# A change to a kernel

A Trainium2 kernel in raw Bass for eight cores. Each change is traced through the code before it is run; then its result is given, and at the end why.

## The inputs

From the reference program:

~~~python
D_MODEL = 1024
BATCH = 32
SEQ = 256
DEPTH = 1
DEC_BATCH = 4
DEC_SEQ = 1024
GRID_W = 64
CHUNK = 128
N_RET_HEADS = 4
RET_DK = D_MODEL // 8
RET_DV = D_MODEL // 4
RET_QK = N_RET_HEADS * RET_DK
RET_V = N_RET_HEADS * RET_DV
N_SG_GROUPS = 4
SG_WIDTH = D_MODEL
SG_GROUP = SG_WIDTH // N_SG_GROUPS
D_FF = ((8 * D_MODEL // 3 + 127) // 128) * 128
N_MOD = 9
ROPE_THETA = 10000.0
EPS = 1e-6
IN_SIZES = (RET_QK, RET_QK, RET_V, RET_V, SG_WIDTH, SG_WIDTH, 2 * D_MODEL)
IN_WIDTH = sum(IN_SIZES)
IN_SPLITS = tuple(int(s) for s in np.cumsum(IN_SIZES)[:-1])
def setup_inputs(seed: int = 0) -> dict:
    key = jax.random.key(seed)
    ks = jax.random.split(key, 24)
    nrm = lambda k, s, sc=1.0: jax.random.normal(k, s, jnp.float32) * sc
    D = D_MODEL
    base_logit = jnp.log(2.0 ** (5.0 + jnp.arange(N_RET_HEADS, dtype=jnp.float32)) - 1.0)
    return {
        "x_prompt": nrm(ks[0], (BATCH, SEQ, D)),
        "x_sample": nrm(ks[1], (DEC_BATCH, DEC_SEQ, D)),
        "state_ret_fwd": nrm(ks[2], (DEC_BATCH, DEPTH, N_RET_HEADS, RET_DK, RET_DV), 0.3),
        "state_ret_bwd": nrm(ks[3], (DEC_BATCH, DEPTH, N_RET_HEADS, RET_DK, RET_DV), 0.3),
        "c": nrm(ks[4], (DEC_BATCH, D)),
        "c_ctx": nrm(ks[5], (D,)),
        "w_ada": nrm(ks[6], (DEPTH, D, N_MOD * D), 0.3 * D ** -0.5),
        "b_ada": nrm(ks[7], (DEPTH, N_MOD * D), 0.1),
        "g_norm": 1.0 + nrm(ks[8], (DEPTH, 6, D), 0.1),
        "w_ffn1_in": nrm(ks[9], (DEPTH, D, 2 * D_FF), D ** -0.5),
        "w_ffn1_out": nrm(ks[10], (DEPTH, D_FF, D), D_FF ** -0.5),
        "w_in": nrm(ks[11], (DEPTH, D, IN_WIDTH), D ** -0.5),
        "ret_decay_logit": base_logit[None, None, :] + nrm(ks[12], (DEPTH, 2, N_RET_HEADS), 0.1),
        "g_ret": 1.0 + nrm(ks[13], (DEPTH, RET_V), 0.1),
        "w_ret_br": nrm(ks[14], (DEPTH, RET_V, D), RET_V ** -0.5),
        "g_sg": 1.0 + nrm(ks[15], (DEPTH, SG_WIDTH), 0.1),
        "b_sg": nrm(ks[16], (DEPTH, SG_WIDTH), 0.02),
        "w_sp": nrm(ks[17], (DEPTH, N_SG_GROUPS, CHUNK, CHUNK), CHUNK ** -0.5),
        "b_sp": 1.0 + nrm(ks[18], (DEPTH, N_SG_GROUPS, CHUNK), 0.1),
        "w_sg_br": nrm(ks[19], (DEPTH, SG_WIDTH, D), SG_WIDTH ** -0.5),
        "w_out": nrm(ks[20], (DEPTH, D, D), D ** -0.5),
        "w_ffn2_in": nrm(ks[21], (DEPTH, D, 2 * D_FF), D ** -0.5),
        "w_ffn2_out": nrm(ks[22], (DEPTH, D_FF, D), D_FF ** -0.5),
    }
~~~

## The kernel

This version passes the check below. Parts that the changes do not touch are left out, as marked.

~~~python
import numpy as np
from contextlib import ExitStack
import concourse.bass as bass
import concourse.mybir as mybir
from concourse.bass_utils import run_bass_kernel_spmd
F32 = mybir.dt.float32
BF16 = mybir.dt.bfloat16
AF = mybir.ActivationFunctionType
ALU = mybir.AluOpType
D = 1024
DFF = 2816
NTOK = 1536
EPS = 1e-6
NSLOT = 12
# ... lines 15 to 23 left out
    for L in (0, 2):
# ... lines 25 to 27 left out
    for nm in ("v", "g", "vs"):
# ... lines 29 to 41 left out
    def up(self, sem, *names, step=1):
        self.count[sem] = self.count.get(sem, 0) + step
        for name in names:
            self.value[name] = (sem, self.count[sem])
        return self.sems.get(sem), step
    def need(self, eng, *names):
        out = []
        for name in names:
            if name in self.value:
                sem, v = self.value[name]
                if v > self.passed.get((eng, sem), 0):
                    self.passed[(eng, sem)] = v
                    out.append((self.sems.get(sem), v))
        return out
# ... lines 56 to 65 left out
        self.frees = {}
    def take(self, group, *frees):
        b = self.i % self.n
        self.i += 1
        before = self.frees.get(b, ())
        self.frees[b] = frees
        self.place[group] = b
        return b, before
    def take2(self, group, *frees):
        self.i += self.i % 2
        b = self.i % self.n
        self.i += 2
        before = self.frees.get(b, ()) + self.frees.get(b + 1, ())
        self.frees[b] = self.frees[b + 1] = frees
        self.place[group] = b
        return b, before
    def give(self, b, n, group, *frees):
        before = ()
        for i in range(b, b + n):
            before += self.frees.get(i, ())
            self.frees[i] = frees
        self.place[group] = b
        return b, before
    def at(self, group):
        return self.place.get(group, 0)
class Slots:
    def __init__(self):
        self.num = {}
        self.stage = 0
        self.freed = {}
    def at(self, name):
        return self.num.setdefault(name, len(self.num))
    def free(self, name):
        self.freed[name] = self.stage
# ... lines 100 to 104 left out
FILL = {8: ((0, 1), (1, 1)), 9: ((2, 0),), 10: ((2, 1),), 11: ((3, 0),), 12: ((3, 1),)}
def order(on):
# ... lines 107 to 133 stand in the diff
            on("sq", 0, i + 1)
        if i == 11:
            on("ada", 2)
# ... lines 137 to 164 left out
    on("y3", 0, 3)
    on("post", 0, 10)
# ... lines 167 to 191 stand in the diff
    for G in range(2):
        first, last = chunks(G)[0], chunks(G)[-1]
# ... lines 194 to 250 left out
        if G == 0:
            for c in range(8):
# ... lines 253 to 257 left out
                if c >= 3:
                    on("T", 2, c - 3)
                if c in (2, 6):
# ... lines 261 to 267 stand in the diff
            on("UB", 11)
# ... lines 269 to 278 stand in the diff
            on("W", 1, 8 + j)
        if 2 <= j < 6:
# ... lines 281 to 297 left out
def build_program():
# ... lines 299 to 312 left out
    st_out = dram("st_out", [3, 2, 2, 128, 1024], kind="ExternalOutput")
    xs = dram("xs", [NTOK, D], kind="Internal")
    rows_s = dram("rows_s", [9, 2, D], kind="Internal")
    es = ExitStack()
    with es:
        def sb(name, shape, dt=F32):
            return es.enter_context(nc.sbuf_tensor("sb_" + name, shape, dt))
        U = sb("U", [128, 35840], BF16)
        Wt = [sb(f"W{i}", [128, 2048], BF16) for i in range(NSLOT)]
        hT = sb("hT", [128, 8, NTOK], BF16)
        xb = sb("xb", [128, 4, 1024])
        RA = sb("RA", [128, 1024])
        RB = sb("RB", [128, 1024])
        RG = sb("RG", [128, 1024])
        t1 = sb("t1", [128, 1024])
        xn = sb("xn", [128, 2, 1024], BF16)
        junk = sb("junk", [128, 1024], BF16)
        tmp3 = sb("tmp3", [128, 3, 512])
        SS = [sb("Sa", [128, 1024]), sb("Sb", [128, 1024])]
        Sfbf = sb("Sfbf", [128, 1024], BF16)
        MT = sb("MT", [128, 512])
        C = sb("C", [128, 8, 128])
        qdec = sb("qdec", [128, 2, 512], BF16)
        wspT = sb("wspT", [128, 4, 128], BF16)
        identB = sb("identB", [128, 128], BF16)
        cT32 = sb("cT32", [128, 8, 32], BF16)
# ... lines 339 to 342 left out
        rst = sb("rst", [128, 72])
# ... lines 344 to 347 left out
        xst = U[:, 11264:35840].bitcast(F32).rearrange("p (c d) -> p c d", d=1024)
# ... lines 349 to 358 left out
        cT128 = U[:, 6176:7200].rearrange("p (k r) -> p k r", r=128)
        onesf = setf[0:1, 3600:3728]
# ... lines 361 to 366 stand in the diff
        def Sb_(c):
            o = 8192 + c * 1024 if c < 8 else 20480 + (c - 8) * 1024
# ... lines 369 to 374 left out
        rgT_ = [U[:, 16384:24576].rearrange("p (e t) -> p e t", t=1024), U[:, 12288:16384].rearrange("p (e t) -> p e t", t=512)]
        su_ = [U[:, 8192:16384].rearrange("p (e t) -> p e t", t=1024), U[:, 24576:28672].rearrange("p (e t) -> p e t", t=512)]
        ypre_ = [U[:, 0:8192].rearrange("p (e t) -> p e t", t=1024), U[:, 20480:24576].rearrange("p (e t) -> p e t", t=512)]
        sgl = U[:, 28672:30720].bitcast(F32)
        rg = U[:, 30720:31744]
# ... lines 380 to 382 left out
        VS = lambda G, i: (sgl, r_t)[i] if G else xb[:, i, :]
# ... lines 384 to 394 left out
        ps = es.enter_context(nc.psum_tensor("ps", [128, 8, 512], F32))
        def pair(b):
            return ps[:, b:b + 2, :]
        def two(ap):
            return ap.rearrange("p (a q) -> p a q", q=512)
# ... lines 400 to 424 left out
        def n_b(c_):
            return 7 - c_ if c_ < 8 else 27 - c_
# ... lines 427 to 443 stand in the diff
                ins = pe.matmul(out, lhsT=lhsT, rhs=rhs, start=start, stop=stop)
                if names:
                    ins.then_inc(*m.up("pe_sum", *names))
# ... lines 447 to 453 stand in the diff
            def toks(group, b, before, wname, cidx, last, inform):
                t_ = slice(cidx * 128, (cidx + 1) * 128)
                for k in range(8):
                    nm = wname + (k // 4,)
                    w = W(nm)
                    for x in m.need("pe", *before, ("w", nm), ("hT", 1, cidx)):
                        pe.wait_ge(*x)
                    names = [slots.free(nm)] if last and k % 4 == 3 else []
                    if k == 7 and inform:
# ... lines 463 to 504 stand in the diff
                    for q in range(4):
                        nm = ("ada", r, q)
# ... lines 507 to 513 left out
            def T(L, cidx):
                group = ("T_ps", L, cidx)
                b, before = banks.give(banks.at(("T_ps", 1, 5)), 1, group, ("hT", 1, 7)) if (L, cidx) == (1, 7) else banks.take(group, ("hT", L, cidx))
                out = ps[:, b, :].bitcast(BF16)
                src = xn[:, (L * 12 + cidx) % 2, :]
                for k in range(8):
                    for w in m.need("pe", *before, ("xn", L, cidx), ("identB",)):
                        pe.wait_ge(*w)
                    ins = pe.transpose(out=out[:, k * 128:(k + 1) * 128], in_=src[:, k * 128:(k + 1) * 128], identity=identB[:])
# ... lines 523 to 529 stand in the diff
                fill = early and (t == 1 or j > 1) and t < 2
                at, before = banks.give(2, 1, a, ("silu", L, j, t)) if fill else banks.take(a, ("silu", L, j, t))
# ... lines 532 to 534 left out
            def y_mm(L, cidx, kk, half, b, before, last):
                nm = ("w2", L, kk // 2)
# ... lines 537 to 612 left out
            def rgT(G, cidx):
                b, before = banks.give(7, 1, ("rgT_ps", cidx), ("rgT", cidx))
                out = ps[:, b, :].bitcast(BF16)
                for e in range(8):
                    for w in m.need("pe", *before, ("rg", cidx)):
                        pe.wait_ge(*w)
                    ins = pe.transpose(out=out[:, e * 128:(e + 1) * 128], in_=rg[:, e * 128:(e + 1) * 128], identity=identB[:])
                ins.then_inc(*m.up("pe_sum", ("rgT_ps", cidx)))
            def vs(G, cidx):
                toks2(("vs_ps", cidx), ("vs", G), cidx, cidx == chunks(G)[-1], ("gvs", cidx), at={8: 2, 9: 4}.get(cidx, None if G else 4))
# ... lines 623 to 629 stand in the diff
                    for w in m.need("pe", *before, ("vn", cidx), ("wspT",)):
                        pe.wait_ge(*w)
                    mm(ps[:, b, i * 128:(i + 1) * 128], vn_(cidx)[:, e * 128:(e + 1) * 128], wspT[:, e // 2, :], True, True, *([("sp_ps", e, t)] if i == 3 else []))
            def gates(G, e, t):
                last = t == tiles(G)[-1]
# ... lines 635 to 647 stand in the diff
                for kk in range(8):
                    nm = ("wo", G, kk // 2)
                    for half in range(2):
# ... lines 651 to 653 left out
                        names = [slots.free(nm)] if last and kk % 2 and half else []
                        if kk == 7 and half:
# ... lines 656 to 662 stand in the diff
                    steps[name](*args)
            slots.stage = 0
            order(on)
        def act_prog(a):
            junk_by = [("wspT",)]
            def setup():
                for w in m.need("act", ("ld_small",)):
# ... lines 670 to 689 stand in the diff
                for w in m.need("act", ("lg",), ("cc0",), ("karg",), ("ld_tab",)):
                    a.wait_ge(*w)
                a.activation(out=cc[:, 8:16], in_=lg, func=AF.Exp, scale=128.0).then_inc(*m.up("act_tile", ("cc8",)))
                a.activation(out=kd[:], in_=karg, func=AF.Exp).then_inc(*m.up("act_tile", ("kd",)))
                for h in range(4):
                    hs = slice(h * 128, (h + 1) * 128)
# ... lines 696 to 701 stand in the diff
                for w in m.need("act", ("ld_xst", cidx) if L == 0 else ("x", L - 1, cidx), junk_by[0]):
                    a.wait_ge(*w)
                a.activation(out=junk[:], in_=x, func=AF.Square, scale=1.0 / 32, accum_out=ssq[:, n:n + 1]).then_inc(*m.up("act_tile", ("pre_ssq", L, cidx)))
                junk_by[0] = ("pre_ssq", L, cidx)
            def T(L, cidx):
                t = cidx // 4
                frees = [("b_ps", 0, 21, t)] if L == 1 else [("gs_ps", 7, t)] if L == 2 else []
# ... lines 709 to 711 left out
                a.activation(out=hT[:, :, cidx * 128:(cidx + 1) * 128], in_=src.rearrange("p (k q) -> p k q", q=128), func=AF.Copy).then_inc(*m.up("act_tile", ("hT", L, cidx)))
# ... lines 713 to 720 left out
                    ins.then_inc(*m.up("act_tile", ("post_ssq", L, cidx)))
# ... lines 722 to 724 left out
                a.activation(out=two(junk[:]), in_=pair(b), func=AF.Square, scale=1.0 / 32, accum_out=ssq[:, n:n + 1]).then_inc(*m.up("act_tile", ("post_ssq", L, cidx)))
# ... lines 726 to 731 left out
            def K(G, cidx):
                frees = [("y_ps", 0, 11)] if G == 0 else [("ret_ps", 7, 1)]
                for w in m.need("act", ("v_ps", cidx), *frees):
                    a.wait_ge(*w)
                a.activation(out=two(v_(cidx)), in_=pair(banks.at(("v_ps", cidx))), func=AF.Copy).then_inc(*m.up("act_tile", ("v", cidx)))
            def store(n):
                done, where = (("Sb", 7 - n), (0, 1)) if n < 8 else (("Sf", n - 8), (0, 0)) if n < 16 else (("Sb", 27 - n), (0, 1)) if n < 20 else (("Sf", n - 12), (0, 0))
# ... lines 739 to 745 stand in the diff
                    store(n - 1)
# ... lines 747 to 750 left out
                a.activation(out=Sb_(cidx), in_=S_in(n), func=AF.Identity, scale=cc[:, ct:ct + 1]).then_inc(*m.up("act_tile", ("Sbbf", cidx)))
            def kq(G, cidx):
# ... lines 753 to 764 left out
                a.activation(out=Sfbf[:], in_=S_in(n), func=AF.Identity, scale=cc[:, ct:ct + 1]).then_inc(*m.up("act_tile", ("Sfbf", cidx)))
# ... lines 766 to 772 left out
                ins.then_inc(*m.up("act_tile", ("normed", cidx)))
# ... lines 774 to 777 left out
                a.activation(out=rgT_[G][:, :, tok(G, cidx)], in_=src.rearrange("p (e q) -> p e q", q=128), func=AF.Copy).then_inc(*m.up("act_tile", ("rgT", cidx)))
            def g(G, cidx):
                free = {0: ("y_ps", 0, 11), 1: ("st_x", 11), 8: ("vn", 6), 9: ("st_x", 19)}.get(cidx, ("rg", cidx - 2))
                for w in m.need("act", ("g_ps", cidx), free, ("xn", 1, 11) if G == 0 else ("xn", 2, 7)):
                    a.wait_ge(*w)
                a.activation(out=two(sgl_[cidx % 2]), in_=pair(banks.at(("g_ps", cidx))), func=AF.Silu).then_inc(*m.up("act_tile", ("sgl", cidx)))
            def vs(G, cidx):
# ... lines 785 to 791 stand in the diff
            def u(G, e, t):
                i, before = tring.take(("ubuf", e, t), ("su", e, t))
                for w in m.need("act", ("u_ps", e, t), ("qrot", 7), *before):
                    a.wait_ge(*w)
                a.activation(out=tmp3[:, i, :], in_=ps[:, banks.at(("u_ps", e, t)), :], func=AF.Gelu_apprx_tanh).then_inc(*m.up("act_tile", ("u", e, t)))
            def gates(G, e, t):
                for nm in ("r", "s"):
                    i, before = tring.take((f"sig_{nm}", e, t), ("ypre", e, t))
# ... lines 800 to 806 stand in the diff
            def setup():
                v.memset(cc[:], 0.0).then_inc(*m.up("dve_tile", ("cc_zero",)))
                v.memset(ones, 1.0).then_inc(*m.up("dve_tile", ("ones",)))
                v.memset(onesf, 1.0).then_inc(*m.up("dve_tile", ("onesf",)))
                v.memset(quad, 0.0).then_inc(*m.up("dve_tile", ("quad0",)))
# ... lines 812 to 820 stand in the diff
                v.tensor_copy(out=cols[:, 0:24], in_=c(O_GRET, 24)).then_inc(*m.up("dve_tile", ("cols",)))
                for w in m.need("dve", ("lg1",)):
                    v.wait_ge(*w)
                v.tensor_scalar(out=lg, in0=lg, scalar1=-1.0, scalar2=0.0, op0=ALU.mult, op1=ALU.add).then_inc(*m.up("dve_tile", ("lg",)))
# ... lines 825 to 827 left out
                v.tensor_copy(out=cc[:, 1:2], in_=c(O_FLAG)).then_inc(*m.up("dve_tile", ("cc0",)))
# ... lines 829 to 831 left out
                v.tensor_scalar(out=karg[:, 4:8], in0=lg[:, 4:8], scalar1=c(O_P), scalar2=0.0, op0=ALU.mult, op1=ALU.add).then_inc(*m.up("dve_tile", ("karg",)))
                for h in range(4):
                    hs = slice(h * 128, (h + 1) * 128)
                    v.tensor_scalar(out=earg[:, hs], in0=c(O_A, 128), scalar1=lg[:, h:h + 1], scalar2=0.0, op0=ALU.mult, op1=ALU.add).then_inc(*m.up("dve_tile", ("earg0", h)))
                    for w in m.need("dve", ("earg0", h)):
                        v.wait_ge(*w)
                    v.scalar_tensor_tensor(out=earg[:, hs], in0=c(O_B, 128), scalar=lg[:, 4 + h:5 + h], in1=earg[:, hs], op0=ALU.mult, op1=ALU.add).then_inc(*m.up("dve_tile", ("earg", h)))
                for w in m.need("dve", ("cc8",)):
                    v.wait_ge(*w)
                v.tensor_scalar(out=cc[:, 16:24], in0=cc[:, 8:16], scalar1=c(O_FLAG), scalar2=0.0, op0=ALU.mult, op1=ALU.add).then_inc(*m.up("dve_tile", ("cc",)))
                for w in m.need("dve", ("earg_e",)):
                    v.wait_ge(*w)
                v.tensor_tensor(out=MT[:].rearrange("p (h i) -> p h i", i=128), in0=earg.rearrange("p (h i) -> p h i", i=128), in1=c(O_ID, 128).unsqueeze(1).to_broadcast([128, 4, 128]), op=ALU.add).then_inc(*m.up("dve_tile", ("MT0",)))
                for w in m.need("dve", ("MT0",)):
                    v.wait_ge(*w)
                v.tensor_scalar(out=MT[:], in0=MT[:], scalar1=128.0 ** -0.5, scalar2=0.0, op0=ALU.mult, op1=ALU.add).then_inc(*m.up("dve_tile", ("MT",)))
                for w in m.need("dve", ("qe",)):
                    v.wait_ge(*w)
                for a in range(2):
                    ins = v.tensor_scalar(out=qdec[:, a, :], in0=qe[:, a, :], scalar1=128.0 ** -0.5, scalar2=0.0, op0=ALU.mult, op1=ALU.add)
                ins.then_inc(*m.up("dve_tile", ("qdec",)))
                rs = ps[:, banks.at(("rs_ps",)), :]
                for e in range(8):
                    gs = slice((e // 2) * 128, (e // 2) * 128 + 128)
                    for w in m.need("dve", ("rs_ps",), ("ld_bsp",), ("cols",)):
# ... lines 857 to 877 stand in the diff
                src = ps[:, banks.at(("ada_ps", r)), 0:256]
                kind = r % 3
                frees = [("st_row", r - 4)] if r >= 4 else []
                for w in m.need("dve", ("ada_ps", r), ("ld_quad",), *frees):
                    v.wait_ge(*w)
                v.scalar_tensor_tensor(out=dst, in0=src, scalar=(1.0 if kind == 1 else 0.0), in1=quad[:, r, :], op0=ALU.add, op1=ALU.add).then_inc(*m.up("dve_tile", ("ada_b", r) if kind else ("adar", r)))
# ... lines 884 to 888 left out
                    v.scalar_tensor_tensor(out=dst, in0=dst, scalar=coef, in1=gn, op0=ALU.mult, op1=ALU.mult).then_inc(*m.up("dve_tile", ("adar", r)))
# ... lines 890 to 894 left out
                v.scalar_tensor_tensor(out=t1[:], in0=x, scalar=rst[:, n:n + 1], in1=RA_(L, cidx)[:], op0=ALU.mult, op1=ALU.mult).then_inc(*m.up("dve_tile", ("xa", L, cidx)))
# ... lines 896 to 900 left out
                v.tensor_tensor(out=xn[:, n % 2, :], in0=t1[:], in1=RB_(L, cidx)[:], op=ALU.add).then_inc(*m.up("dve_tile", ("xn", L, cidx)))
# ... lines 902 to 911 left out
                        v.scalar_tensor_tensor(out=t1[:, hs], in0=ps[:, b + half, :], scalar=rst[:, n:n + 1], in1=RG[:, hs], op0=ALU.mult, op1=ALU.mult).then_inc(*m.up("dve_tile", ("y_half", half)))
                        for w in m.need("dve", ("y_half", half), ("ld_x", L, cidx)):
                            v.wait_ge(*w)
                        v.tensor_tensor(out=x[:, hs], in0=x[:, hs], in1=t1[:, hs], op=ALU.add).then_inc(*m.up("dve_tile", ("x_half", half)))
# ... lines 916 to 918 left out
                v.scalar_tensor_tensor(out=two(t1[:]), in0=pair(b), scalar=rst[:, n:n + 1], in1=two(RG[:]), op0=ALU.mult, op1=ALU.mult).then_inc(*m.up("dve_tile", ("y_read", L, cidx)))
                for w in m.need("dve", ("y_read", L, cidx), ("ld_x", L, cidx)):
                    v.wait_ge(*w)
                v.tensor_tensor(out=x, in0=x, in1=t1[:], op=ALU.add).then_inc(*m.up("dve_tile", ("x", L, cidx)))
# ... lines 923 to 938 left out
                v.tensor_tensor(out=t1[:, 512:1024].rearrange("p (h d) -> p h d", d=128), in0=xv, in1=rope_t[:, cidx, 1:3, :].rearrange("p a d -> p (a d)").unsqueeze(1).to_broadcast([128, 4, 128]), op=ALU.mult).then_inc(*m.up("dve_tile", done))
# ... lines 940 to 947 left out
                v.tensor_tensor(out=dv[:, :, 1, :], in0=av[:, :, 1, :], in1=bv[:, :, 0, :], op=ALU.add).then_inc(*m.up("dve_tile", done))
# ... lines 949 to 957 left out
                    v.tensor_copy(out=k_(cidx), in_=src).then_inc(*m.up("dve_tile", ("k", cidx), ("k_read", cidx)))
                for w in m.need("dve", ("k", cidx), ("kd",), ("ub_ps", cidx + 2) if cidx < 6 or cidx in (8, 9) else ("uf_ps", 7) if G else ("y_ps", 0, 11)):
                    v.wait_ge(*w)
                v.tensor_tensor(out=kw[cidx % 2].rearrange("p (h d) -> p h d", d=128), in0=k_(cidx).rearrange("p (h d) -> p h d", d=128), in1=kd[:, 4:8].unsqueeze(2).to_broadcast([128, 4, 128]), op=ALU.mult).then_inc(*m.up("dve_tile", ("kbw", cidx)))
# ... lines 962 to 1068 left out
            def gates(G, e, t):
# ... lines 1070 to 1075 left out
                v.tensor_tensor(out=tmp3[:, is_, :], in0=tmp3[:, is_, :], in1=ps[:, banks.at(("sg_ps", e, t)), :], op=ALU.mult).then_inc(*m.up("dve_tile", ("m_s", e, t)))
                for w in m.need("dve", ("m_s", e, t), ("sp_ps", 7, 1) if G == 0 else ("o_ps", 11)):
                    v.wait_ge(*w)
# ... lines 1079 to 1085 stand in the diff
            names = list(slots.num)
            at = {"stage": 0, "load": 0}
            def setup():
                g.dma_start(out=wsp_n, in_=w_sp.rearrange("g i j -> i g j")).then_inc(*m.up("ld_wsp", ("ld_wsp",), step=16))
            def weights():
# ... lines 1091 to 1097 stand in the diff
                    name = names[i]
                    key = name if name[0] in ("ada", "w1", "w2") else ("w1",) + name[1:] if name[0] == "w1t" else name[:1] + name[2:]
                    g.dma_start(out=Wt[i % NSLOT][:], in_=w_all[WIDX[key]]).then_inc(*m.up(f"w{i % NSLOT}", ("w", name), step=16))
# ... lines 1101 to 1139 left out
            def on(name, *args):
                at["stage"] += 1
                if name in steps:
                    steps[name](*args)
                weights()
            order(on)
        def sp_prog(s):
            def load_xst(i):
                s.dma_start(out=xst[:, i, :], in_=x_in[i * 128:(i + 1) * 128, :]).then_inc(*m.up(f"ld_xst{i}", ("ld_xst", i), step=16))
            def setup():
                s.dma_start(out=small[:, O_P127:NS], in_=small_d[:, O_P127:NS]).then_inc(*m.up("ld_small", ("ld_small",), step=16))
                s.dma_start(out=RB[0:1, :], in_=mod0_d[0]).then_inc(*m.up("ld_mod0", step=16))
                s.dma_start(out=RA[0:1, :], in_=mod0_d[1]).then_inc(*m.up("ld_mod0", step=16))
                s.dma_start(out=RG[0:1, :], in_=mod0_d[2]).then_inc(*m.up("ld_mod0", ("ld_mod0",), step=16))
                s.dma_start(out=small[:, O_ID:O_A], in_=small_d[:, O_ID:O_A]).then_inc(*m.up("ld_id", ("ld_id",), step=16))
# ... lines 1155 to 1169 stand in the diff
                s.dma_start(out=dst[:], in_=rows_s[r, sl:sl + 1, :].partition_broadcast(128)).then_inc(*m.up("ld_" + nm, done, step=16))
# ... lines 1171 to 1186 stand in the diff
                    row(RG, "RG", 1, 1, ("RA", 0, 1), ("RA", 0, 0))
                if r == 2:
# ... lines 1189 to 1388 left out
~~~

## The check

Each version is built for the chip and then run in the instruction-level simulator with its race detector on. The run must end, and the outputs must be finite and agree with the reference within bounds. A version can fail by a data race, a semaphore race, a deadlock, NaN or inf, wrong values, a read of memory that it has not written, or a refusal by the build. The simulator fills memory that was never written with NaN and refuses most reads of bytes that still belong to an earlier tile. The race detector takes semaphore waits and drains, with what follows from them, as order. Queue order serves between TensorE's matmuls and transposes, except in the row-tile case below; on another engine it does not order a compute instruction's write after an earlier compute instruction's read, whatever the distance. It also counts as data races, when nothing orders them, two engines on one PSUM bank and 32-partition quadrant, reads included; two matmuls from different row tiles of one tiling mode into one bank and quadrant; and two Pool instructions in which different Q7 cores both read or both write the same 16 partitions, the cores being counted from each operand's start partition. A wait on an engine's compute instruction covers its earlier compute instructions. Most reads of SBUF or PSUM bytes last written under another tensor's name are refused, padding included.

## Change 1, to the kernel above

~~~diff
--- before.py
+++ after.py
@@ -107,27 +107,27 @@
     on("setup")
     for c in range(4):
         on("sq", 0, c)
-    on("ada0")
-    on("pre", 0, 0)
+    on("ada1")
+    on("ada", 1)
     for c in range(4):
-        if c < 3:
-            on("pre", 0, c + 1)
-        on("T", 0, c)
-        if c < 2:
-            on("ada", c)
-    on("row", 0)
-    on("row", 1)
-    on("sq", 0, 4)
-    on("pre", 0, 4)
-    for i, (j, t) in enumerate([(j, 0) for j in range(4)] + [(j, t) for j in range(8) for t in range(2) if j > 3 or t]):
-        if i < 3:
-            on("sq", 0, i + 5)
-            on("pre", 0, i + 5)
-        elif 11 <= i < 15:
+        on("scale", c)
+    for q in range(4):
+        on("ada0", q)
+        on("Tq", q)
+        if q == 1:
+            on("row", 1)
+    for i, (j, t) in enumerate([(j, 0) for j in range(5)] + [(j, t) for j in range(8) for t in range(2) if j > 4 or t]):
+        if 11 <= i < 15:
             on("pre", 0, i - 3)
         on("hid", 0, j, t)
+        if i == 0:
+            on("ada", 0)
+            on("row", 0)
         if i < 4:
-            on("T", 0, i + 4)
+            on("sq", 0, i + 4)
+            on("pre", 0, i + 4)
+        if 1 <= i < 5:
+            on("T", 0, i + 3)
         elif 12 <= i:
             on("T", 0, i - 4)
         if 7 <= i < 11:
@@ -167,25 +167,23 @@
     on("y3", 0, 4)
     on("K", 0, 7)
     on("post", 0, 11)
+    on("sq", 1, 9)
+    on("pre", 1, 9)
     on("T", 1, 8)
     on("K", 0, 6)
     on("UB", 7)
-    on("sq", 1, 9)
-    on("pre", 1, 9)
+    on("sq", 1, 10)
+    on("pre", 1, 10)
+    on("T", 1, 9)
     on("K", 0, 5)
     on("UB", 6)
-    on("T", 1, 9)
-    on("sq", 1, 10)
-    on("pre", 1, 10)
+    on("sq", 1, 11)
+    on("pre", 1, 11)
+    on("T", 1, 10)
     on("K", 0, 4)
     on("UB", 5)
-    on("T", 1, 10)
-    on("sq", 1, 11)
-    on("pre", 1, 11)
-    on("K", 0, 3)
-    on("UB", 4)
     on("T", 1, 11)
-    for c in range(2, -1, -1):
+    for c in range(3, -1, -1):
         on("K", 0, c)
         on("UB", c + 1)
     on("UB", 0)
@@ -261,7 +259,6 @@
                     on("K", 1, 11 if c == 2 else 10)
             on("sq", 2, 6)
             on("pre", 2, 6)
-            on("hid", 2, 0, 0)
             on("T", 2, 5)
             on("sq", 2, 7)
             on("pre", 2, 7)
@@ -269,10 +266,11 @@
             on("K", 1, 9)
             on("T", 2, 6)
             on("UB", 10)
-            on("hid", 2, 1, 0)
             on("T", 2, 7)
+            on("hid", 2, 0, 0)
             on("K", 1, 8)
             on("UB", 9)
+            on("hid", 2, 1, 0)
             on("UB", 8)
     for j in range(7):
         if j < 4:
@@ -361,6 +359,8 @@
         RA_ = lambda L, c: RA if L == 2 or c < 8 else SS[1] if L else RG
         RB_ = lambda L, c: RB if L == 2 or c < 8 else SS[0]
         quad = xb[:].rearrange("p a d -> p (a d)")[:, 0:3840].rearrange("p (r e) -> p r e", e=256)
+        def xn4(c):
+            return xn[:, c, :] if c < 2 else t1[:].bitcast(BF16)[:, (c - 2) * 1024:(c - 1) * 1024]
         def v_(c):
             o = c * 1024 if c < 8 else 16384 + (c - 8) * 1024
             return U[:, o:o + 1024]
@@ -427,17 +427,18 @@
         def n_f(c_):
             return 8 + c_ if c_ < 8 else 12 + c_
         def S_out(n):
-            return xb[:, n // 2, :] if n < 4 else SS[(n // 2) % 2][:]
+            return xb[:, 0, :] if n < 2 else SS[(n // 2) % 2][:]
         def S_in(n):
             return xb[:, 0, :] if n == 0 else xb[:, 2, :] if n == 8 else S_out(n if n % 2 else n - 1)
         def S_free(n):
-            return [("st_s", n - 3)] if n % 2 == 0 and n > 6 else [("xn", 1, 11)] if n in (4, 6) else [("st_x", 9), ("xn", 1, 9)] if n == 2 else []
+            return [("st_s", n - 3)] if n % 2 == 0 and n > 4 else [("xn", 1, 11)] if n in (2, 4) else []
         m = Marks()
         banks = Ring(8)
         tring = Ring(3)
         slots = Slots()
         def pe_prog(pe):
             held = []
+            before = {}
             def W(name):
                 return Wt[slots.at(name) % NSLOT]
             def mm(out, lhsT, rhs, start, stop, *names):
@@ -447,7 +448,7 @@
             def feat(group, b, before, wname, c0, rhs, ready, last, *names):
                 for k in range(8):
                     w = W(wname)
-                    for x in m.need("pe", *before, ("w", wname), *ready):
+                    for x in m.need("pe", *before, ("w", wname), *ready(k)):
                         pe.wait_ge(*x)
                     done = [slots.free(wname)] if last and k == 7 else []
                     mm(ps[:, b, :], w[:, k * 256 + c0:k * 256 + c0 + 128], rhs(k), k == 0, k == 7, *([group, *names] if k == 7 else []), *done)
@@ -463,42 +464,52 @@
                         names.append(group)
                     mm(ps[:, b, :], hT[:, k, t_], w[:, (k % 4) * 512:(k % 4) * 512 + 512], k == 0, k == 7, *names)
             def toks2(group, wname, cidx, last, *frees, at=None):
-                if at is None:
-                    b, before = banks.take2(group, *frees)
-                    free = [before, before]
-                else:
-                    free = [banks.give(at + 1, 1, group, *frees)[1]]
-                    b, before = banks.give(at, 1, group, *frees)
-                    free.insert(0, before)
+                b, before = banks.take2(group, *frees) if at is None else banks.give(at, 2, group, *frees)
                 for half in range(2):
-                    toks(group, b + half, free[half], wname + (half,), cidx, last, half == 1)
+                    toks(group, b + half, before, wname + (half,), cidx, last, half == 1)
             def setup():
                 b, before = banks.take(("wspT_ps",), ("wspT",))
                 for g in range(4):
                     for w in m.need("pe", ("ld_wsp",), ("identB",)):
                         pe.wait_ge(*w)
                     mm(ps[:, b, g * 128:(g + 1) * 128], wsp_n[:, g, :], identB[:], True, True, *([("wspT_ps",)] if g == 3 else []))
-                for nm, row in (("RG", RG), ("RA", RA), ("RB", RB)):
-                    b, before = banks.take2((nm + "_ps",), (nm + "0",))
-                    for half in range(2):
-                        for w in m.need("pe", ("ld_mod0",), ("onesf",), *before):
-                            pe.wait_ge(*w)
-                        mm(ps[:, b + half, :], onesf, row[0:1, half * 512:(half + 1) * 512], True, True, *([(nm + "_ps",)] if half else []))
+                b, before = banks.take2(("RG_ps",), ("RG0",))
+                for half in range(2):
+                    for w in m.need("pe", ("ld_mod0",), ("onesf",), *before):
+                        pe.wait_ge(*w)
+                    mm(ps[:, b + half, :], onesf, RG[0:1, half * 512:(half + 1) * 512], True, True, *([("RG_ps",)] if half else []))
                 b, before = banks.take(("rs_ps",), ("C",))
                 for w in m.need("pe", ("wspT",), ("ones",), *before):
                     pe.wait_ge(*w)
                 mm(ps[:, b, :], ones, wspT[:].rearrange("p g i -> p (g i)"), True, True, ("rs_ps",))
-            def ada0():
+            def mod(r, q, row, *names):
+                nm = ("ada", r, q)
+                w = W(nm)
+                out = ps[:, banks.at(("mod_ps", r)) + q // 2, (q % 2) * 256:(q % 2) * 256 + 256]
+                for x in m.need("pe", ("ld_mod0",), ("onesf",), *(before[r] if q == 0 else ())):
+                    pe.wait_ge(*x)
+                mm(out, onesf, row[0:1, q * 256:(q + 1) * 256], True, False)
+                for k in range(8):
+                    for x in m.need("pe", ("w", nm), ("cT128",)):
+                        pe.wait_ge(*x)
+                    mm(out, cT128[:, k, :], w[:, k * 256:(k + 1) * 256], False, k == 7, *(names if k == 7 else []))
+            def ada1():
                 for r in (1, 0):
-                    b, before = banks.take2(("mod_ps", r), ("mod_read", r))
-                    for q in range(4):
-                        nm = ("ada", r, q)
-                        w = W(nm)
-                        out = ps[:, b + q // 2, (q % 2) * 256:(q % 2) * 256 + 256]
-                        for k in range(8):
-                            for x in m.need("pe", *before, ("w", nm), ("cT128",)):
-                                pe.wait_ge(*x)
-                            mm(out, cT128[:, k, :], w[:, k * 256:(k + 1) * 256], k == 0, k == 7, *([("mod_ps", r, q // 2)] if k == 7 and q % 2 else []))
+                    before[r] = banks.take2(("mod_ps", r), ("mod_read", r))[1]
+                for q in range(4):
+                    mod(1, q, RA, *([("mod_ps", 1, q // 2)] if q % 2 else []))
+            def ada0(q):
+                mod(0, q, RB, ("mod_ps", 0, q))
+            def Tq(q):
+                b, before = banks.take(("Tq_ps", q), ("hTq", q, 0), ("hTq", q, 1))
+                out = ps[:, b, :].bitcast(BF16)
+                for cidx in range(4):
+                    for k in range(2):
+                        for w in m.need("pe", *before, ("xnq", cidx, q), ("identB",)):
+                            pe.wait_ge(*w)
+                        ins = pe.transpose(out=out[:, (4 * k + cidx) * 128:(4 * k + cidx + 1) * 128], in_=xn4(cidx)[:, (2 * q + k) * 128:(2 * q + k + 1) * 128], identity=identB[:])
+                    if cidx % 2:
+                        ins.then_inc(*m.up("pe_sum", ("Tq_ps", q, cidx // 2), *([("T_ps", 0, cidx - 1), ("T_ps", 0, cidx)] if q == 3 else [])))
             def ada(r):
                 b, before = banks.take(("ada_ps", r), ("adar", r))
                 for k in range(8):
@@ -523,7 +534,10 @@
                 ins.then_inc(*m.up("pe_sum", ("T_ps", L, cidx)))
             def hid(L, j, t):
                 rhs = lambda k: hT[:, k, t * 512:(t + 1) * 512]
-                ready = [("hT", L, 4 * t + i) for i in range(4)]
+                if (L, j, t) == (0, 0, 0):
+                    ready = lambda k: [("hTq", k // 2, 0), ("hTq", k // 2, 1)]
+                else:
+                    ready = lambda k: [("hT", L, 4 * t + i) for i in range(4)]
                 early = L == 2 and j < 4
                 name = ("w1t" if early and t == 2 else "w1", L, j)
                 a, b = ("a_ps", L, j, t), ("b_ps", L, j, t)
@@ -623,7 +637,7 @@
             def u(G, e, t):
                 last = t == tiles(G)[-1]
                 b, before = banks.take(("u_ps", e, t), ("u", e, t))
-                feat(("u_ps", e, t), b, before, ("u", G, e // 2), (e % 2) * 128, lambda k: hT[:, k, t * 512:(t + 1) * 512], [("hT", 1, 4 * t + 3)], last and e % 2 == 1)
+                feat(("u_ps", e, t), b, before, ("u", G, e // 2), (e % 2) * 128, lambda k: hT[:, k, t * 512:(t + 1) * 512], lambda k: [("hT", 1, 4 * t + 3)], last and e % 2 == 1)
             def sp(G, e, t):
                 b, before = banks.take(("sp_ps", e, t), ("sp_read", e, t))
                 for i, cidx in enumerate(range(4 * t, 4 * t + 4)):
@@ -635,13 +649,13 @@
                 gt = gtile(G, t)
                 hx = lambda k: hT[:, k, t * 512:(t + 1) * 512]
                 b, before = banks.take(("gr_ps", e, t), ("sig_r", e, t))
-                feat(("gr_ps", e, t), b, before, ("gt", G, e), 0, hx, [], False)
+                feat(("gr_ps", e, t), b, before, ("gt", G, e), 0, hx, lambda k: [], False)
                 b, before = banks.take(("gs_ps", e, t), ("sig_s", e, t))
-                feat(("gs_ps", e, t), b, before, ("gt", G, e), 128, hx, [], last)
+                feat(("gs_ps", e, t), b, before, ("gt", G, e), 128, hx, lambda k: [], last)
                 b, before = banks.take(("ret_ps", e, t), ("m_r", e, t))
-                feat(("ret_ps", e, t), b, before, ("br", G, e), 0, lambda k: rgT_[G][:, k, gt], [("rgT", 4 * t + 3), ("gain", G, e)], False)
+                feat(("ret_ps", e, t), b, before, ("br", G, e), 0, lambda k: rgT_[G][:, k, gt], lambda k: [("rgT", 4 * t + 3), ("gain", G, e)], False)
                 b, before = banks.take(("sg_ps", e, t), ("m_s", e, t))
-                feat(("sg_ps", e, t), b, before, ("br", G, e), 128, lambda k: su_[G][:, k, gt], [("su", 7, t)], last)
+                feat(("sg_ps", e, t), b, before, ("br", G, e), 128, lambda k: su_[G][:, k, gt], lambda k: [("su", 7, t)], last)
             def Wo(G, cidx):
                 last = cidx == chunks(G)[-1]
                 b, before = banks.take2(("y_ps", 1, cidx), ("y_read", 1, cidx))
@@ -656,7 +670,7 @@
                             names.append(("y_ps", 1, cidx))
                         o_ = (kk % 2) * 1024 + half * 512
                         mm(ps[:, b + half, :], ypre_[G][:, kk, tok(G, cidx)], w[:, o_:o_ + 512], kk == 0, kk == 7, *names)
-            steps = {"setup": setup, "ada0": ada0, "ada": ada, "T": T, "hid": hid, "y": y, "y3": y3, "K": K, "UB": UB, "q": q, "g": g, "kq": kq, "uf": uf, "sc": sc, "o": o, "rgT": rgT, "vs": vs, "u": u, "sp": sp, "gates": gates, "W": Wo}
+            steps = {"setup": setup, "ada1": ada1, "ada0": ada0, "Tq": Tq, "ada": ada, "T": T, "hid": hid, "y": y, "y3": y3, "K": K, "UB": UB, "q": q, "g": g, "kq": kq, "uf": uf, "sc": sc, "o": o, "rgT": rgT, "vs": vs, "u": u, "sp": sp, "gates": gates, "W": Wo}
             def on(name, *args):
                 slots.stage += 1
                 if name in steps:
@@ -670,20 +684,18 @@
                     a.wait_ge(*w)
                 c2 = c(O_C2, 16).rearrange("p (k s) -> p k s", s=2)
                 a.activation(out=cT128, in_=c2[:, :, 0:1].to_broadcast([128, 8, 128]), func=AF.Silu).then_inc(*m.up("act_tile", ("cT128",)))
-                a.activation(out=cT32[:].rearrange("p k (r s) -> p k r s", s=2), in_=c2.unsqueeze(2).to_broadcast([128, 8, 16, 2]), func=AF.Silu).then_inc(*m.up("act_tile", ("cT32",)))
-                for w in m.need("act", ("wspT_ps",)):
-                    a.wait_ge(*w)
-                a.activation(out=wspT[:].rearrange("p g i -> p (g i)"), in_=ps[:, banks.at(("wspT_ps",)), :], func=AF.Copy).then_inc(*m.up("act_tile", ("wspT",)))
-                for nm, row in (("RG", RG), ("RB", RB)):
-                    for w in m.need("act", (nm + "_ps",)):
-                        a.wait_ge(*w)
-                    a.activation(out=two(row[:]), in_=pair(banks.at((nm + "_ps",))), func=AF.Copy).then_inc(*m.up("act_tile", (nm + "0",)))
                 for w in m.need("act", ("ld_lgt",)):
                     a.wait_ge(*w)
                 a.activation(out=lg, in_=lgt, func=AF.Exp, scale=-1.0).then_inc(*m.up("act_tile", ("lg0",)))
                 for w in m.need("act", ("lg0",)):
                     a.wait_ge(*w)
                 a.activation(out=lg, in_=lg, func=AF.Ln, bias=c(O_ONE), scale=1.0).then_inc(*m.up("act_tile", ("lg1",)))
+                for w in m.need("act", ("wspT_ps",)):
+                    a.wait_ge(*w)
+                a.activation(out=wspT[:].rearrange("p g i -> p (g i)"), in_=ps[:, banks.at(("wspT_ps",)), :], func=AF.Copy).then_inc(*m.up("act_tile", ("wspT",)))
+                for w in m.need("act", ("RG_ps",)):
+                    a.wait_ge(*w)
+                a.activation(out=two(RG[:]), in_=pair(banks.at(("RG_ps",))), func=AF.Copy).then_inc(*m.up("act_tile", ("RG0",)))
                 for w in m.need("act", ("earg", 3)):
                     a.wait_ge(*w)
                 a.activation(out=earg, in_=earg, func=AF.Exp).then_inc(*m.up("act_tile", ("earg_e",)))
@@ -696,6 +708,17 @@
                     a.activation(out=qe[:, 0, hs], in_=c(O_I1, 128), func=AF.Exp, scale=lg[:, h:h + 1])
                     ins = a.activation(out=qe[:, 1, hs], in_=c(O_I2, 128), func=AF.Exp, scale=lg[:, 4 + h:5 + h])
                 ins.then_inc(*m.up("act_tile", ("qe",)))
+                a.activation(out=cT32[:].rearrange("p k (r s) -> p k r s", s=2), in_=c2.unsqueeze(2).to_broadcast([128, 8, 16, 2]), func=AF.Silu).then_inc(*m.up("act_tile", ("cT32",)))
+            def Tq(q):
+                for w in m.need("act", ("Tq_ps", q, q < 3)):
+                    a.wait_ge(*w)
+                src = ps[:, banks.at(("Tq_ps", q)), :].bitcast(BF16).rearrange("p (k t) -> p k t", t=512)
+                n = 512 if q < 3 else 256
+                a.activation(out=hT[:, 2 * q:2 * q + 2, 0:n], in_=src[:, :, 0:n], func=AF.Copy).then_inc(*m.up("act_tile", ("hTq", q, 0), *([("hT", 0, 0), ("hT", 0, 1)] if q == 3 else [])))
+                if q == 3:
+                    for w in m.need("act", ("mod_ps", 0, 3)):
+                        a.wait_ge(*w)
+                    a.activation(out=two(RB[:]), in_=pair(banks.at(("mod_ps", 0))), func=AF.Copy).then_inc(*m.up("act_tile", ("RB", 0, 0), ("mod_read", 0)))
             def sq(L, cidx):
                 n = L * 12 + cidx
                 x = xst[:, cidx, :] if L == 0 else xb[:, (n - 12) % 4, :]
@@ -739,7 +762,7 @@
                 cidx, d = done[1], where[1]
                 for w in m.need("act", done):
                     a.wait_ge(*w)
-                a.dma_start(out=st_out[cidx // 4, (cidx % 4) // 2, d], in_=S_out(n)).then_inc(*m.up(f"st_s{(n // 2) % 2 if n > 3 else 2 + n // 2}", ("st_s", n), step=16))
+                a.dma_start(out=st_out[cidx // 4, (cidx % 4) // 2, d], in_=S_out(n)).then_inc(*m.up(f"st_s{(n // 2) % 2 if n > 1 else 2}", ("st_s", n), step=16))
             def UB(cidx):
                 ct, n = ct_b(cidx), n_b(cidx)
                 if n % 2 == 0 and n not in (0, 16):
@@ -785,7 +808,7 @@
                 first, last = chunks(G)[0], chunks(G)[-1]
                 if cidx == (first + 1 if G else last):
                     store(n_f(last))
-                free = [("vn", cidx - 2)] if cidx - 2 >= first else [("rg", last - 1 + cidx % 2)] if G else [("st_s", 2 * cidx + 1), ("Sb", 5 - 2 * cidx), ("Sbbf", 5 - 2 * cidx)]
+                free = [("vn", cidx - 2)] if cidx - 2 >= first else [("rg", last - 1 + cidx % 2)] if G else [("st_x", 9), ("xn", 1, 9)] if cidx else [("st_s", 1), ("Sb", 5), ("Sbbf", 5)]
                 for w in m.need("act", ("vs_ps", cidx), *free):
                     a.wait_ge(*w)
                 a.activation(out=two(VS(G, cidx % 2)), in_=pair(banks.at(("vs_ps", cidx))), func=AF.Gelu_apprx_tanh).then_inc(*m.up("act_tile", ("gvs", cidx)))
@@ -800,7 +823,7 @@
                     for w in m.need("act", (f"g{nm}_ps", e, t), *before):
                         a.wait_ge(*w)
                     a.activation(out=tmp3[:, i, :], in_=ps[:, banks.at((f"g{nm}_ps", e, t)), :], func=AF.Sigmoid).then_inc(*m.up("act_tile", (f"sig_{nm}", e, t)))
-            steps = {"setup": setup, "sq": sq, "T": T, "post": post, "hid": hid, "K": K, "UB": UB, "rgT": rgT, "kq": kq, "uf": uf, "norm": norm, "g": g, "vs": vs, "u": u, "gates": gates}
+            steps = {"setup": setup, "sq": sq, "Tq": Tq, "T": T, "post": post, "hid": hid, "K": K, "UB": UB, "rgT": rgT, "kq": kq, "uf": uf, "norm": norm, "g": g, "vs": vs, "u": u, "gates": gates}
             order(lambda name, *x: steps[name](*x) if name in steps else None)
         def dve_prog(v):
             t1_by = [("C",)]
@@ -812,9 +835,6 @@
                 for w in m.need("dve", ("ld_id",)):
                     v.wait_ge(*w)
                 v.tensor_copy(out=identB[:], in_=c(O_ID, 128)).then_inc(*m.up("dve_tile", ("identB",)))
-                for w in m.need("dve", ("RA_ps",), ("RG0",)):
-                    v.wait_ge(*w)
-                v.scalar_tensor_tensor(out=two(RA[:]), in0=pair(banks.at(("RA_ps",))), scalar=1.0, in1=two(RG[:]), op0=ALU.add, op1=ALU.mult).then_inc(*m.up("dve_tile", ("RA0",)))
                 v.memset(cols[:, 24:28], -0.5).then_inc(*m.up("dve_tile", ("half",)))
                 for w in m.need("dve", ("ld_small",), ("ld_tab",)):
                     v.wait_ge(*w)
@@ -857,21 +877,32 @@
                         v.wait_ge(*w)
                     ins = v.scalar_tensor_tensor(out=C[:, e, :], in0=rs[:, gs], scalar=cols[:, 16 + e:17 + e], in1=bsp_b[:, gs], op0=ALU.mult, op1=ALU.add)
                 ins.then_inc(*m.up("dve_tile", ("C",)))
-            def ada0():
+            def ada1():
+                b = banks.at(("mod_ps", 1))
                 for half in range(2):
                     hs = slice(half * 512, (half + 1) * 512)
-                    for w in m.need("dve", ("mod_ps", 1, half), ("RA0",), t1_by[0]):
+                    for w in m.need("dve", ("mod_ps", 1, half), ("RG0",)):
                         v.wait_ge(*w)
-                    v.tensor_tensor(out=t1[:, hs], in0=RG[:, hs], in1=ps[:, banks.at(("mod_ps", 1)) + half, :], op=ALU.mult).then_inc(*m.up("dve_tile", ("gmod", half), *([("mod_read", 1)] if half else [])))
-                    for w in m.need("dve", ("gmod", half)):
+                    v.scalar_tensor_tensor(out=RA[:, hs], in0=ps[:, b + half, :], scalar=1.0, in1=RG[:, hs], op0=ALU.add, op1=ALU.mult).then_inc(*m.up("dve_tile", *([("RA", 0, 0), ("mod_read", 1)] if half else [])))
+            def scale(cidx):
+                for w in m.need("dve", ("pre_rstd", 0, cidx), ("RA", 0, 0)):
+                    v.wait_ge(*w)
+                v.scalar_tensor_tensor(out=xst[:, cidx, :], in0=xst[:, cidx, :], scalar=rst[:, cidx:cidx + 1], in1=RA[:], op0=ALU.mult, op1=ALU.mult).then_inc(*m.up("dve_tile", ("xs", cidx)))
+            def ada0(q):
+                qs = slice(q * 256, (q + 1) * 256)
+                shift = ps[:, banks.at(("mod_ps", 0)) + q // 2, (q % 2) * 256:(q % 2) * 256 + 256]
+                for cidx in range(4):
+                    for w in m.need("dve", ("mod_ps", 0, q), ("xs", cidx)):
                         v.wait_ge(*w)
-                    v.tensor_tensor(out=RA[:, hs], in0=RA[:, hs], in1=t1[:, hs], op=ALU.add).then_inc(*m.up("dve_tile", ("RA", 0, 0)))
-                for half in range(2):
-                    hs = slice(half * 512, (half + 1) * 512)
-                    for w in m.need("dve", ("mod_ps", 0, half), ("RB0",)):
-                        v.wait_ge(*w)
-                    v.tensor_tensor(out=RB[:, hs], in0=RB[:, hs], in1=ps[:, banks.at(("mod_ps", 0)) + half, :], op=ALU.add).then_inc(*m.up("dve_tile", *([("RB", 0, 0), ("mod_read", 0)] if half else [])))
-                t1_by[0] = ("RA", 0, 0)
+                    v.tensor_tensor(out=xn4(cidx)[:, qs], in0=xst[:, cidx, qs], in1=shift, op=ALU.add).then_inc(*m.up("dve_tile", ("xnq", cidx, q)))
+                t1_by[0] = ("Tq_ps", 3, 1)
+            def Tq(q):
+                if q < 3:
+                    return
+                for w in m.need("dve", ("Tq_ps", q, 1)):
+                    v.wait_ge(*w)
+                src = ps[:, banks.at(("Tq_ps", q)), :].bitcast(BF16).rearrange("p (k t) -> p k t", t=512)
+                v.tensor_copy(out=hT[:, 6:8, 256:512], in_=src[:, :, 256:512]).then_inc(*m.up("dve_tile", ("hTq", q, 1), ("hT", 0, 2), ("hT", 0, 3)))
             def row(r):
                 i = r // 3
                 dst = SS[1][:, (r % 4) * 256:(r % 4) * 256 + 256]
@@ -1079,7 +1110,7 @@
                 v.tensor_tensor(out=ypre_[G][:, e, gtile(G, t)], in0=tmp3[:, ir, :], in1=tmp3[:, is_, :], op=ALU.add).then_inc(*m.up("dve_tile", ("ypre", e, t)))
                 if t == tiles(G)[-1] and e < 6:
                     gain(G, e + 2)
-            steps = {"setup": setup, "ada0": ada0, "row": row, "pre": pre, "post": post, "hid": hid, "K": K, "UB": UB, "q": q, "qa": qa, "qd": qd, "uf": uf, "sc": sc, "o": o, "rg": rg_, "vst": vst, "vn": vn, "sp": sp, "gates": gates}
+            steps = {"setup": setup, "ada1": ada1, "scale": scale, "ada0": ada0, "Tq": Tq, "row": row, "pre": pre, "post": post, "hid": hid, "K": K, "UB": UB, "q": q, "qa": qa, "qd": qd, "uf": uf, "sc": sc, "o": o, "rg": rg_, "vst": vst, "vn": vn, "sp": sp, "gates": gates}
             order(lambda name, *a: steps[name](*a) if name in steps else None)
         def pool_prog(g):
             half = cols[:, 24:28]
@@ -1091,7 +1122,7 @@
                 while at["load"] < len(names):
                     i = at["load"]
                     if i >= NSLOT:
-                        if slots.freed[names[i - NSLOT]] > at["stage"] - 3:
+                        if slots.freed[names[i - NSLOT]] > at["stage"]:
                             return
                         for w in m.need("pool", ("free", names[i - NSLOT])):
                             g.wait_ge(*w)
@@ -1155,15 +1186,16 @@
                 s.dma_start(out=lgt, in_=rows_d[:, R_LG:R_LG + 8].partition_broadcast(128)).then_inc(*m.up("ld_lgt", ("ld_lgt",), step=16))
                 s.dma_start(out=small[:, O_A:O_P127], in_=small_d[:, O_A:O_P127]).then_inc(*m.up("ld_tab", ("ld_tab",), step=16))
                 s.dma_start(out=bsp_b, in_=rows_d[:, R_BSP:R_BSP + 512].partition_broadcast(128)).then_inc(*m.up("ld_bsp", ("ld_bsp",), step=16))
-                load_xst(0)
+                for i in range(4):
+                    load_xst(i)
                 for w in m.need("sp", ("quad0",)):
                     s.wait_ge(*w)
                 for q in range(4):
                     s.dma_start(out=quad[32 * q:32 * q + 2].rearrange("p r e -> p (r e)"), in_=quad_d[q]).then_inc(*m.up("ld_quad", ("ld_quad",), step=16))
-                for w in m.need("sp", ("w", ("ada", 0, 0))):
-                    s.wait_ge(*w)
-                for i in range(1, 8):
-                    load_xst(i)
+                for i in range(4):
+                    for w in m.need("sp", ("w", ("w1", 0, i))):
+                        s.wait_ge(*w)
+                    load_xst(4 + i)
             def row(dst, nm, r, sl, done, *frees):
                 for w in m.need("sp", ("st_row", r), *frees):
                     s.wait_ge(*w)
@@ -1171,16 +1203,19 @@
             def load_x(n):
                 L, cidx = divmod(n, 12)
                 src = x_in if L == 0 else xs
-                held = [("rg", 7)] if n == 15 else [("rg", 11)] if n == 23 else [("Sf", 0), ("Sfbf", 0)] if n == 14 else []
+                held = [("rg", 7)] if n == 15 else [("rg", 11)] if n == 23 else [("Sf", 0), ("Sfbf", 0)] if n == 14 else [("st_s", 1), ("Sb", 5), ("Sbbf", 5)] if n == 12 else []
                 for w in m.need("sp", *([("st_x", n - 12)] if L else [("adar", 8)]), *held, *([("st_x", n - 4), ("xn",) + divmod(n + 8, 12)] if n >= 4 else [])):
                     s.wait_ge(*w)
                 s.dma_start(out=xb[:, n % 4, :], in_=src[cidx * 128:(cidx + 1) * 128, :]).then_inc(*m.up(f"ld_x{n % 4}", ("ld_x", L, cidx), step=16))
             def rows(r):
-                for w in m.need("sp", ("adar", r)):
-                    s.wait_ge(*w)
-                for q in range(4):
-                    s.dma_start(out=rows_s[r, :, q * 256:(q + 1) * 256], in_=SS[1][32 * q:32 * q + 2, (r % 4) * 256:(r % 4) * 256 + 256]).then_inc(*m.up(f"st_row{r}", ("st_row", r), step=16))
                 if r == 1:
+                    return
+                for i in (1, 0) if r == 0 else (r,):
+                    for w in m.need("sp", ("adar", i)):
+                        s.wait_ge(*w)
+                    for q in range(4):
+                        s.dma_start(out=rows_s[i, :, q * 256:(q + 1) * 256], in_=SS[1][32 * q:32 * q + 2, (i % 4) * 256:(i % 4) * 256 + 256]).then_inc(*m.up(f"st_row{i}", ("st_row", i), step=16))
+                if r == 0:
                     for i in range(8, 12):
                         load_xst(i)
                     row(SS[0], "s0", 0, 1, ("RB", 0, 1))
~~~

### Trace

**1. Inventory.**
- `order`: `ada0` splits into `ada1`, `scale`, `ada0(q)` and `Tq(q)`. `pre`/`T` for chunks 0-3 go. `hid`, `UB`, `T(1,·)` and `hid(2,·)` move.
- `xn4`: four bf16 rows over `xn` and `t1`.
- `S_out`/`S_free`: `xb` slot 0 for n<2, `SS` afterwards.
- PE: `feat` takes `ready(k)`; `toks2` merges its frees; RA/RB broadcasts become K=1 matmuls inside `mod`; new `Tq`.
- ACT: setup reordered; new `Tq` copies a PSUM bank to `hT` and banks of `mod_ps` 0 to `RB`.
- DVE: `ada1`, `scale`, `ada0(q)`, `Tq(3)`.
- ACT `store` semaphore names and `vs` frees change.
- Pool: load gate `> at["stage"]`.
- SP: `xst` 0-3 load early, 4-7 after the `w1` loads; `load_x(12)` held; `rows` stores 1 and 0 together.

**2. Banks by hand.** `Ring(8)`: `wspT_ps` takes bank 0. `RG_ps` does `take2` from i=1, rounded to 2, giving banks 2-3, i=4. `rs_ps` takes 4, i=5. `ada1`: r=1 rounds to banks 6-7, i=8; r=0 takes banks 0-1, i=10, freed by `("wspT",)`. `ada(1)` takes bank 2. `Tq(0..3)` take 3, 4, 5, 6. Bank 6 is freed by `("mod_read", 1)`, which DVE `ada1` raises on its second half, so reuse of bank 6 waits for that reader. Bank 4 waits for `("C",)`.

**3. `ada1`: does DVE overwrite `RA` under PE?** PE reads `row[0:1, q*256:...]` of `RA`. DVE half 0 runs after `("mod_ps",1,0)`, raised at q=1, and writes columns 0:512 while PE reads 512:1024 for q=2,3. DVE reads bank 6 while PE fills bank 7. Disjoint on both counts. The result RG·(1+row+ps) equals the old two-step form.

**4. `mod` accumulation.** The K=1 fp32 matmul has `start` True, then eight bf16 matmuls add, the last with stop. For q=1, `first_mm` clears bank 0's bits again, but the q=0 group is already closed and its data stays, as the Trainium skill's PSUM page states. Sums are right.

**5. `mod(0,1)` against DVE on bank 0.** DVE `ada0(0)` reads bank 0 columns 0:256 as `shift`; PE later writes columns 256:512 of that bank. Between them PE runs `Tq(0)`, which waits `("xnq", cidx, 0)` for all four `cidx`, so DVE's reads have ended. The same holds for q=2 to 3 on bank 1.

**6. `t1` reuse.** `ada0` writes `t1` through `xn4(2)` and `xn4(3)` without the old `t1_by` wait on `("C",)`. It does wait `("xs", cidx)`, a `dve_tile` mark made after `C`, and a wait on an engine's compute instruction covers its earlier compute instructions. Covered. Later `t1_by` is `("Tq_ps", 3, 1)`, PE's last read of those rows.

**7. `scale`** overwrites `xst` in place after `("pre_rstd",0,cidx)`. That mark's producer lies in left-out lines, so nothing is concluded from it. The residual is reloaded from `x_in` in `load_x`, so the in-place write does not damage it.

**8. `Tq(0..2)`.** ACT waits `("Tq_ps", q, q < 3)`. `True` equals 1 as a key, so this is the mark raised after `cidx` 3, with all transposes into the bank done. The 512-column copy is ordered.

**9. `Tq(3)`: is the half-way mark safe?** Here `q < 3` is False, so ACT waits `("Tq_ps", 3, 0)`, raised by PE in `if cidx % 2:` at `cidx`=1. PE then goes on with `cidx` 2 and 3, whose output is `out[:, (4*k+cidx)*128 : ...]`, with `out = ps[:, b, :].bitcast(BF16)`, b=6: 1024 bf16, one 2 KiB bank. Their only waits are `("xnq",2,3)` and `("xnq",3,3)`, marks raised by DVE `ada0(3)`. Neither depends on ACT's copy in `Tq(3)`.

Meanwhile ACT issues `a.activation(out=hT[:, 6:8, 0:256], in_=src[:, :, 0:256])`, reading bank 6 on all partitions. The bytes are different columns, but bank and quadrants are the same. The PSUM page says collisions go by bank and quadrant, not by address, and the check counts this pair. PE's four remaining transposes and ACT's read have no edge in either direction.

**10. Same step, DVE against ACT.** DVE `Tq(3)` waits `("Tq_ps", 3, 1)` and copies `src[:, :, 256:512]` from bank 6 too. It carries no wait on ACT's `("hTq",3,0)`. Two reads of one bank by two engines are counted as well, so a second unordered pair stands on bank 6.

**11. `RB` copy.** ACT then waits `("mod_ps",0,3)` and reads `pair(0)`, banks 0-1. DVE `ada0(3)` reads bank 1 columns 256:512 for `cidx` 0..3. Through `("Tq_ps",3,0)` ACT knows only that `xnq(0,3)` and `xnq(1,3)` are done; `cidx` 2 and 3 may still be reading bank 1. A third unordered pair. The write of `RB` itself follows PE's last read of `RB[0:1]`, through `mod_ps(0,3)`.

**12. Remaining marks.** `("T_ps",0,0..3)` are raised by PE at q=3, so `pre(0,4)` can find a producer for its `xn` slot. `("hT",0,0..3)` come from ACT and DVE `Tq(3)`. For `hid(0,0,0)`, `ready(k)` asks `("hTq",k//2,0)` and `(…,1)`; the second exists only for k//2=3, and for smaller q the first covers all 512 columns.

**13. State slots.** n=0,1 use `xb` 0; `load_x(12)` and `vs(0,0)` wait `("st_s",1)`, `("Sb",5)`, `("Sbbf",5)`. n=2 and 4 wait `("xn",1,11)`, and `pre(1,11)` now precedes `UB(5)` in the order. n=6 waits `("st_s",3)`, its slot's last store. These orders match the new mapping.

**14. Pool gate and SP.** With `> at["stage"]` Pool may block at the end of stage s on a free made by PE within s. That is a cycle only if PE's stage s needs a later Pool load or step. Loads 0-11 need no free, so `ada` 1, `ada` 0 and `w1` 0-3 arrive, as do SP's waits on `("w",("w1",0,i))`. Pool's later steps are left out, so only this start is closed.

**15. Weighing.** No illegal operand, refusal or early cycle was found before the first `hid`. The faults of steps 9 to 11 come at `Tq(3)`. They rest on absent edges, not on timing, so a detector that counts waits meets them on every schedule. The forecast is a data race: PE transposes against ACT's read of PSUM bank 6, with ACT/DVE pairs on banks 6 and 1 beside it.

Verdict before the run: it fails with a data race (chance of passing: 4 in 100).

### Result

The version failed with a data race.

~~~text
PsumBankConflict: PSUM bank conflict (core 0): Activation READ(ps) and the earlier PE WRITE(ps) both use PSUM bank 6, partitions 0-31, and nothing orders them: the earlier instruction is PE instruction #141 and engine Activation is only synchronized with PE instructions through #139.
Prior Instruction I-215 :  PE Matmult out=[dt.bfloat16@ps_set+6912:[[8192, 128], [1, 128]]] in=[dt.bfloat16@sb_identB_set:[[128, 128], [1, 128]], dt.bfloat16@sb_t1_set+896:[[2048, 128], [1, 128]]] start_tensor_calc=True stop_tensor_calc=True is_transpose=True tile_size=(128, 128) tile_position=(0, 0) 
Current Instruction I-7228 : ACT Activation out=[dt.bfloat16@sb_hT_set+9216:[[12288, 128], [1536, 2], [1, 256]]] in=[dt.bfloat16@ps_set+6144:[[8192, 128], [512, 2], [1, 256]], 0, 1, 0] func=ActivationFunctionType.Copy  update:S[act_tile]++1
~~~

## Trying a fix

Step 9 found this: PE #141 is `cidx` 2, `k` 1 of `Tq(3)` (6144 + 768 = 6912), and ACT's half-way wait reaches only #139. ACT needs mark 1, which also closes step 11's pair; step 10's pair needs DVE to wait for `("hTq", 3, 0)`.

~~~diff
--- before.py
+++ after.py
@@ -711,5 +711,5 @@
                 a.activation(out=cT32[:].rearrange("p k (r s) -> p k r s", s=2), in_=c2.unsqueeze(2).to_broadcast([128, 8, 16, 2]), func=AF.Silu).then_inc(*m.up("act_tile", ("cT32",)))
             def Tq(q):
-                for w in m.need("act", ("Tq_ps", q, q < 3)):
+                for w in m.need("act", ("Tq_ps", q, 1)):
                     a.wait_ge(*w)
                 src = ps[:, banks.at(("Tq_ps", q)), :].bitcast(BF16).rearrange("p (k t) -> p k t", t=512)
@@ -900,5 +900,5 @@
                 if q < 3:
                     return
-                for w in m.need("dve", ("Tq_ps", q, 1)):
+                for w in m.need("dve", ("Tq_ps", q, 1), ("hTq", q, 0)):
                     v.wait_ge(*w)
                 src = ps[:, banks.at(("Tq_ps", q)), :].bitcast(BF16).rearrange("p (k t) -> p k t", t=512)
~~~

ACT now reads bank 6 after PE's last transpose, and banks 0 and 1 after DVE's four `xnq` reads, which that transpose needed. DVE reads bank 6 after ACT's copy. No cycle arises: ACT waits on PE, PE on DVE's earlier `ada0(3)`, and DVE's `Tq(3)` on ACT. The risk is a second fault in the moved steps, the new state slots or the Pool gate, whose left-out lines cannot be checked. Chance of passing: 62 in 100.

The patched version passed the check.

The run confirms that with both waits in place the version passes; it was not run on a chip. It shows neither wait alone, so steps 10 and 11 still rest on the code. The patch cures the fault: each added wait supplies a missing order. It gives up the overlaps that the split of `Tq(3)` allowed, of ACT's copy with PE's last four transposes and with DVE's copy.

## Why change 1 failed

The rule comes from the check and the Trainium skill's PSUM page: accesses by two engines to one bank and 32-partition quadrant need an order, whichever columns they use. Before the change, `T(0, c)` took its bank for one chunk and raised `("T_ps", L, cidx)` only after its eighth transpose.

A chip can be harmed (not run). The PSUM page measured a TensorE write overlapping a ScalarE read in one bank and quadrant raising `PSUM_COLLISION`, status 1004, disjoint columns included, and found that colliding readers mostly get wrong data. Here that needs the two to overlap in time.

The trace in hindsight. Step 9 decided it and holds. The failing run stopped at the first pair, so the pairs of steps 10 and 11, on banks 6 and 1, were not reported. The code left both unordered, and the patched version orders both, but no run tested either alone. Step 7 said that its producer is in left-out lines. Step 12's remark on `pre(0,4)` rests on left-out lines too, and step 14 closed only the start of Pool's loads; the patched version leaves those lines as they were and passed.

To carry over. When a change raises a mark part-way through filling a PSUM bank so that another engine may start early, list what the other engines may still do in that bank and quadrant, reads as well as writes: disjoint columns do not separate two engines; a wait, another bank or another quadrant does.
